# Final output stage: token-major residual add with per-token RMS scale, new PSUM bank rotation and semaphores

A Trainium2 kernel in raw Bass, reviewed for correctness before it was run.

## The reference

~~~python
import math
import jax
import jax.numpy as jnp
from jax import lax
import numpy as np
D_MODEL = 2048
BATCH = 1
SEQ = 512
DEPTH = 2
DEC_BATCH = 8
DEC_SEQ = 1
PAST_LEN = 512
PAGE_SIZE = 128
N_META = 16
NORM_EPS = 1e-6
POOL_WIDTH = D_MODEL // 2
POOL_WINDOWS = (2, 4, 8, 16)
POOL_GROUP = POOL_WIDTH // len(POOL_WINDOWS)
POOL_CTX = max(POOL_WINDOWS) - 1
ATTN_WIDTH = D_MODEL // 2
DA_HEADS = 8
DA_VDIM = ATTN_WIDTH // DA_HEADS
DA_QKDIM = DA_VDIM // 2
DA_SCALE = DA_QKDIM ** -0.5
ROT_DIM = DA_QKDIM // 4
ROPE_THETA = 500000.0
LAMBDA_INIT = 0.8 - 0.6 * math.exp(-0.3 * 0)
Q_BLOCK = 128
EVEN_SPLITS = [POOL_WIDTH, 2 * POOL_WIDTH, 2 * POOL_WIDTH + ATTN_WIDTH,
               2 * POOL_WIDTH + 2 * ATTN_WIDTH, 2 * POOL_WIDTH + 3 * ATTN_WIDTH]
EVEN_IN = 2 * POOL_WIDTH + 4 * ATTN_WIDTH
GLA_HEADS = 4
GLA_KW = D_MODEL // 2
GLA_VW = D_MODEL
GLA_KDIM = GLA_KW // GLA_HEADS
GLA_VDIM = GLA_VW // GLA_HEADS
GLA_RANK = 16
GLA_TAU = 16.0
GLA_CHUNK = 64
ODD_SPLITS = [GLA_KW, 2 * GLA_KW, 2 * GLA_KW + GLA_VW, 2 * GLA_KW + 2 * GLA_VW]
ODD_IN = 2 * GLA_KW + 2 * GLA_VW + GLA_RANK
kernel_name = 'meta_pool_diffattn_gla_decode_step'
def rms_norm(x, g):
    xf = x.astype(jnp.float32)
    y = xf * lax.rsqrt(jnp.mean(xf * xf, axis=-1, keepdims=True) + NORM_EPS)
    return (y * g.astype(jnp.float32)).astype(x.dtype)
def partial_rope(x, positions):
    half = ROT_DIM // 2
    inv = jnp.power(ROPE_THETA, -jnp.arange(half, dtype=jnp.float32) * 2.0 / ROT_DIM)
    ang = positions.astype(jnp.float32)[:, None] * inv[None, :]
    cos = jnp.cos(ang)[None, :, None, None, :]
    sin = jnp.sin(ang)[None, :, None, None, :]
    xf = x.astype(jnp.float32)
    x1 = xf[..., :half]
    x2 = xf[..., half:ROT_DIM]
    out = jnp.concatenate([x1 * cos - x2 * sin, x2 * cos + x1 * sin, xf[..., ROT_DIM:]], axis=-1)
    return out.astype(x.dtype)
def multiscale_pool(u, prev, positions):
    T = u.shape[1]
    ext = jnp.concatenate([prev.astype(u.dtype), u], axis=1)
    cs = jnp.cumsum(ext.astype(jnp.float32), axis=1)
    cs = jnp.pad(cs, ((0, 0), (1, 0), (0, 0)))
    means = []
    for gi, w in enumerate(POOL_WINDOWS):
        c0, c1 = gi * POOL_GROUP, (gi + 1) * POOL_GROUP
        hi = cs[:, POOL_CTX + 1:POOL_CTX + 1 + T, c0:c1]
        lo = cs[:, POOL_CTX + 1 - w:POOL_CTX + 1 - w + T, c0:c1]
        cnt = jnp.minimum(w, positions + 1).astype(jnp.float32)
        means.append((hi - lo) / cnt[None, :, None])
    mean = jnp.concatenate(means, axis=-1)
    return (mean - u.astype(jnp.float32)).astype(u.dtype), ext[:, -POOL_CTX:]
def diff_attn_prompt(q, k, v, lam):
    B, L = q.shape[0], q.shape[1]
    n_blk = -(-L // Q_BLOCK)
    pad = n_blk * Q_BLOCK - L
    qb = jnp.pad(q, ((0, 0), (0, pad), (0, 0), (0, 0), (0, 0)))
    qb = qb.reshape(B, n_blk, Q_BLOCK, DA_HEADS, 2, DA_QKDIM).transpose(1, 0, 2, 3, 4, 5)
    starts = jnp.arange(n_blk, dtype=jnp.int32) * Q_BLOCK
    key_pos = jnp.arange(L, dtype=jnp.int32)
    def block(args):
        q_blk, start = args
        q_pos = start + jnp.arange(Q_BLOCK, dtype=jnp.int32)
        s = jnp.einsum('bqhmd,bkhmd->bhmqk', q_blk, k).astype(jnp.float32) * DA_SCALE
        s = jnp.where(key_pos[None, :] <= q_pos[:, None], s, -jnp.inf)
        p = jax.nn.softmax(s, axis=-1)
        pd = p[:, :, 0] - lam * p[:, :, 1]
        return jnp.einsum('bhqk,bkhe->bqhe', pd.astype(v.dtype), v)
    o = lax.map(block, (qb, starts))
    return o.transpose(1, 0, 2, 3, 4).reshape(B, n_blk * Q_BLOCK, DA_HEADS, DA_VDIM)[:, :L]
def diff_attn_sample(q, k, v, k_past, v_past, lam):
    S = q.shape[1]
    P = k_past.shape[1]
    s_past = jnp.einsum('bqhmd,bkhmd->bhmqk', q, k_past).astype(jnp.float32)
    s_new = jnp.einsum('bqhmd,bkhmd->bhmqk', q, k).astype(jnp.float32)
    s_new = jnp.where(jnp.tril(jnp.ones((S, S), dtype=bool)), s_new, -jnp.inf)
    p = jax.nn.softmax(jnp.concatenate([s_past, s_new], axis=-1) * DA_SCALE, axis=-1)
    pd = (p[:, :, 0] - lam * p[:, :, 1]).astype(v.dtype)
    return (jnp.einsum('bhqk,bkhe->bqhe', pd[..., :P], v_past)
            + jnp.einsum('bhqk,bkhe->bqhe', pd[..., P:], v))
def even_layer(h, positions, pool_prev, kv_past, pre_g, post_g, w_in, pool_w, pool_scale,
               lq1, lk1, lq2, lk2, subln_g, w_out):
    B, T, _ = h.shape
    z = rms_norm(h, pre_g) @ w_in
    u, pool_gate, q, k, v, attn_gate = jnp.split(z, EVEN_SPLITS, axis=-1)
    d, pool_state = multiscale_pool(u, pool_prev, positions)
    pool_out = jnp.einsum('btgc,gcd->btgd', d.reshape(B, T, len(POOL_WINDOWS), POOL_GROUP), pool_w)
    pool_out = pool_out.reshape(B, T, POOL_WIDTH) * pool_scale
    q = partial_rope(q.reshape(B, T, DA_HEADS, 2, DA_QKDIM), positions)
    k = partial_rope(k.reshape(B, T, DA_HEADS, 2, DA_QKDIM), positions)
    v = v.reshape(B, T, DA_HEADS, DA_VDIM)
    lam = (jnp.exp(jnp.sum(lq1.astype(jnp.float32) * lk1.astype(jnp.float32)))
           - jnp.exp(jnp.sum(lq2.astype(jnp.float32) * lk2.astype(jnp.float32))) + LAMBDA_INIT)
    if kv_past is None:
        o = diff_attn_prompt(q, k, v, lam)
    else:
        o = diff_attn_sample(q, k, v, kv_past[0], kv_past[1], lam)
    o = rms_norm(o, subln_g) * (1.0 - LAMBDA_INIT)
    mix = jnp.concatenate([pool_out * jax.nn.silu(pool_gate),
                           o.reshape(B, T, ATTN_WIDTH) * jax.nn.silu(attn_gate)], axis=-1)
    h = h + rms_norm(mix @ w_out, post_g)
    return h, k.reshape(B, T, DA_HEADS, 2 * DA_QKDIM), v, pool_state
def gla_scan(q, k, v, g, s0, chunk):
    B, T = q.shape[0], q.shape[1]
    n = T // chunk
    def to_chunks(a):
        return a.reshape(B, n, chunk, GLA_HEADS, a.shape[-1]).transpose(1, 0, 3, 2, 4)
    causal = jnp.tril(jnp.ones((chunk, chunk), dtype=bool))[:, :, None]
    def step(state, xs):
        qc, kc, vc, gc = xs
        b = jnp.cumsum(gc, axis=2)
        o_inter = jnp.einsum('bhtd,bhde->bhte', qc * jnp.exp(b), state)
        decay = jnp.exp(jnp.where(causal, b[:, :, :, None, :] - b[:, :, None, :, :], -jnp.inf))
        scores = jnp.einsum('bhtsd,bhsd->bhts', qc[:, :, :, None, :] * decay, kc)
        o = o_inter + jnp.einsum('bhts,bhse->bhte', scores, vc)
        b_last = b[:, :, -1:, :]
        state = (jnp.exp(b_last[:, :, 0, :])[..., None] * state
                 + jnp.einsum('bhsd,bhse->bhde', kc * jnp.exp(b_last - b), vc))
        return state, o
    state, o = lax.scan(step, s0.astype(jnp.float32),
                        (to_chunks(q), to_chunks(k), to_chunks(v), to_chunks(g)))
    o = o.transpose(1, 0, 3, 2, 4).reshape(B, T, GLA_HEADS, GLA_VDIM)
    return o, state
def odd_layer(h, s0, has_meta, pre_g, post_g, w_in, wa2, ba, norm_g, w_out):
    B, T, _ = h.shape
    z = rms_norm(h, pre_g) @ w_in
    q, k, v, gate, lr = jnp.split(z, ODD_SPLITS, axis=-1)
    q = q.reshape(B, T, GLA_HEADS, GLA_KDIM) * (GLA_KDIM ** -0.5)
    k = k.reshape(B, T, GLA_HEADS, GLA_KDIM)
    v = v.reshape(B, T, GLA_HEADS, GLA_VDIM)
    g = jax.nn.log_sigmoid((lr @ wa2 + ba).astype(jnp.float32)) / GLA_TAU
    g = g.reshape(B, T, GLA_HEADS, GLA_KDIM)
    if has_meta:
        o_m, st = gla_scan(q[:, :N_META], k[:, :N_META], v[:, :N_META], g[:, :N_META], s0, N_META)
        o_r, st = gla_scan(q[:, N_META:], k[:, N_META:], v[:, N_META:], g[:, N_META:], st, GLA_CHUNK)
        o = jnp.concatenate([o_m, o_r], axis=1)
    else:
        o, st = gla_scan(q, k, v, g, s0, T)
    o = rms_norm(o.astype(h.dtype), norm_g).reshape(B, T, GLA_VW) * jax.nn.silu(gate)
    h = h + rms_norm(o @ w_out, post_g)
    return h, st
def setup_inputs(seed: int = 0) -> dict:
    key = jax.random.key(seed)
    ks = jax.random.split(key, 32)
    f32 = jnp.float32
    n_pages = PAST_LEN // PAGE_SIZE
    n_used = DEC_BATCH * n_pages
    n_phys = n_used + max(1, n_used // 4)
    nrm = lambda i, shape, s: jax.random.normal(ks[i], shape, f32) * s
    gain = lambda i, n: 1.0 + 0.02 * jax.random.normal(ks[i], (n,), f32)
    page_table = jax.random.permutation(ks[6], n_phys)[:n_used].reshape(DEC_BATCH, n_pages).astype(jnp.int32)
    return {
        'x_prompt': nrm(0, (BATCH, SEQ, D_MODEL), 1.0),
        'x_sample': nrm(1, (DEC_BATCH, DEC_SEQ, D_MODEL), 1.0),
        'cache_k': nrm(2, (n_phys, PAGE_SIZE, DA_HEADS, 2 * DA_QKDIM), 1.0),
        'cache_v': nrm(3, (n_phys, PAGE_SIZE, DA_HEADS, DA_VDIM), 1.0),
        'state_pool': nrm(4, (DEC_BATCH, POOL_CTX, POOL_WIDTH), 1.0),
        'state_gla': nrm(5, (DEC_BATCH, GLA_HEADS, GLA_KDIM, GLA_VDIM), 1.0),
        'page_table': page_table,
        'meta_tokens': nrm(7, (N_META, D_MODEL), 1.0),
        'pre_norm_0': gain(8, D_MODEL),
        'post_norm_0': gain(9, D_MODEL),
        'w_in_0': nrm(10, (D_MODEL, EVEN_IN), D_MODEL ** -0.5),
        'pool_w_0': nrm(11, (len(POOL_WINDOWS), POOL_GROUP, POOL_GROUP), POOL_GROUP ** -0.5),
        'pool_scale_0': gain(12, POOL_WIDTH),
        'lambda_q1_0': nrm(13, (DA_QKDIM,), 0.1),
        'lambda_k1_0': nrm(14, (DA_QKDIM,), 0.1),
        'lambda_q2_0': nrm(15, (DA_QKDIM,), 0.1),
        'lambda_k2_0': nrm(16, (DA_QKDIM,), 0.1),
        'subln_0': gain(17, DA_VDIM),
        'w_out_0': nrm(18, (POOL_WIDTH + ATTN_WIDTH, D_MODEL), (POOL_WIDTH + ATTN_WIDTH) ** -0.5),
        'pre_norm_1': gain(19, D_MODEL),
        'post_norm_1': gain(20, D_MODEL),
        'w_in_1': nrm(21, (D_MODEL, ODD_IN), D_MODEL ** -0.5),
        'gla_wa2_1': nrm(22, (GLA_RANK, GLA_KW), GLA_RANK ** -0.5),
        'gla_ba_1': nrm(23, (GLA_KW,), 0.01),
        'gla_norm_1': gain(24, GLA_VDIM),
        'w_out_1': nrm(25, (GLA_VW, D_MODEL), GLA_VW ** -0.5),
    }
def reference(x_prompt, x_sample, cache_k, cache_v, state_pool, state_gla, page_table, meta_tokens,
              pre_norm_0, post_norm_0, w_in_0, pool_w_0, pool_scale_0, lambda_q1_0, lambda_k1_0,
              lambda_q2_0, lambda_k2_0, subln_0, w_out_0,
              pre_norm_1, post_norm_1, w_in_1, gla_wa2_1, gla_ba_1, gla_norm_1, w_out_1):
    B = x_prompt.shape[0]
    Bd, S = x_sample.shape[0], x_sample.shape[1]
    meta = jnp.broadcast_to(meta_tokens[None].astype(x_prompt.dtype), (B, N_META, D_MODEL))
    h_p = jnp.concatenate([meta, x_prompt], axis=1)
    L = h_p.shape[1]
    pos_p = jnp.arange(L, dtype=jnp.int32)
    pos_s = PAST_LEN + jnp.arange(S, dtype=jnp.int32)
    n_pages = page_table.shape[1]
    k_past = cache_k[page_table].reshape(Bd, n_pages * PAGE_SIZE, DA_HEADS, 2, DA_QKDIM)
    v_past = cache_v[page_table].reshape(Bd, n_pages * PAGE_SIZE, DA_HEADS, DA_VDIM)
    h_s = x_sample
    for layer in range(DEPTH):
        if layer % 2 == 0:
            pool_zero = jnp.zeros((B, POOL_CTX, POOL_WIDTH), h_p.dtype)
            h_p, k_new_p, v_new_p, pool_new_p = even_layer(
                h_p, pos_p, pool_zero, None, pre_norm_0, post_norm_0, w_in_0, pool_w_0, pool_scale_0,
                lambda_q1_0, lambda_k1_0, lambda_q2_0, lambda_k2_0, subln_0, w_out_0)
            h_s, k_new_s, v_new_s, pool_new_s = even_layer(
                h_s, pos_s, state_pool, (k_past, v_past), pre_norm_0, post_norm_0, w_in_0, pool_w_0,
                pool_scale_0, lambda_q1_0, lambda_k1_0, lambda_q2_0, lambda_k2_0, subln_0, w_out_0)
        else:
            s_zero = jnp.zeros((B, GLA_HEADS, GLA_KDIM, GLA_VDIM), jnp.float32)
            h_p, gla_new_p = odd_layer(h_p, s_zero, True, pre_norm_1, post_norm_1, w_in_1,
                                       gla_wa2_1, gla_ba_1, gla_norm_1, w_out_1)
            h_s, gla_new_s = odd_layer(h_s, state_gla, False, pre_norm_1, post_norm_1, w_in_1,
                                       gla_wa2_1, gla_ba_1, gla_norm_1, w_out_1)
    gla_new_p = gla_new_p.astype(state_gla.dtype)
    gla_new_s = gla_new_s.astype(state_gla.dtype)
    return (h_p[:, N_META:], h_s, k_new_p, v_new_p, pool_new_p, gla_new_p,
            k_new_s, v_new_s, pool_new_s, gla_new_s)
_drawn_inputs = setup_inputs
def setup_inputs(seed=0):
    import zlib
    import numpy as np
    out = dict(_drawn_inputs(seed))
    spreads = {}
    factors = {'post_norm_0': 2.733,
     'pool_scale_0': 3.887,
     'subln_0': 4.21,
     'post_norm_1': 4.969,
     'gla_ba_1': 8.0,
     'gla_norm_1': 5.005}
    for name, (base, spread) in spreads.items():
        noise = np.random.default_rng([zlib.crc32(name.encode()), seed]).standard_normal(out[name].shape)
        drawn = base * np.exp(spread * noise) if base else spread * noise
        out[name] = jnp.asarray(drawn.astype(out[name].dtype))
    for name, factor in factors.items():
        out[name] = (out[name] * factor).astype(out[name].dtype)
    return out
~~~

## The kernel before

This version passed the check below.

Parts that the change does not touch are left out, as marked.

~~~python
from contextlib import ExitStack
import numpy as np
import concourse.bass as bass
from concourse import mybir
F32 = mybir.dt.float32
F32R = mybir.dt.float32r
I32 = mybir.dt.int32
ALU = mybir.AluOpType
ACT = mybir.ActivationFunctionType
AX = mybir.AxisListType
P = 128
D = 2048
KT = D // P
HC = KT // 2
META, SEQ, NB = 16, 512, 8
TP = META + SEQ
T = TP + NB
TH = T // 2
TT = 4
TAIL = TP - TT * P
TB = T - TT * P
EPS = 1e-6
NH, PAIRS = 8, 4
PAGE, NPG = 128, 4
SCALE = 64 ** -0.5
LAM_INIT = 0.2
CTX = 15
GH, GK, GV, RANK, TAU = 4, 256, 512, 16, 16.0
SUB = 32
PRE0, POST0, PRE1, POST1, PSC, BA, GN, SUBG, SUBG8 = 0, 16, 32, 48, 64, 72, 80, 84, 85
C_U, C_PG, C_Q, C_K, C_V, C_AG = (1024 * i for i in range(6))
G_Q, G_K, G_V, G_G, G_LR = 0, 1024, 2048, 4096, 6144
KOFF = [0, 32, 96, 192]
KLEN = 320
PHYS = 40
RESULT_DVE = [16, 18]
RESULT_ACT = [i for i in range(20) if i not in RESULT_DVE]
TILE_ORDER = [0, 4, 1, 2, 3]
SS_COLS = [(0, TP // 2), (TP // 2, TP), (TP, T)]
class Signal:
    def __init__(self, sem, phases, by=1):
        self.sem, self.by, self.start, self.names, start = sem, by, {}, {}, 0
        for phase, names, times in phases:
            self.start[phase], self.names[phase] = start, list(names)
            start += len(names) * times
    def at(self, phase, name, i=0):
        names = self.names[phase]
        return self.sem, (i * len(names) + (self.start[phase] + names.index(name) + 1)) * self.by
    def before(self, phase, name, i=0):
        names = self.names[phase]
        return self.sem, (i * len(names) + (self.start[phase] + names.index(name))) * self.by
KB = 4
KEY_FETCH = {12: [0, 1], 13: [2, 3], 16: [4], 17: [5, 6], 18: [7]}
QUERY_FETCH = {14: [0, 1, 2, 3], 16: [4], 17: [5, 6], 18: [7]}
VALUE_FETCH = {19: [0, 1], 20: [2, 3], 23: [4, 5, 6, 7]}
KEY_SUM = {11: [0], 12: [1], 13: [2, 3], 14: [4, 5], 15: [6, 7]}
PAIR_TILES = ["qA", "kA", "qB", "kB", "vA", "gA", "vB", "gB", "u0", "u1", "p0", "p1"]
PAIR_PLAN = {
# ... lines 59 to 65 left out
HEAD_LINKS = 14
PAIR_LINKS_ACT, HEAD_LINKS_ACT = 8, 12
HEAD_TILES = ["v0", "v1", "v2", "v3", "q0", "q1", "k0", "k1", "g0", "g1", "g2", "g3"]
HEAD_PLAN = {
# ... lines 70 to 74 left out
PAIR_OPS = [x for s in range(24) for x in PAIR_PLAN.get(s, "").split()]
HEAD_OPS = [x for s in range(24) for x in HEAD_PLAN.get(s, "").split()]
PAIR_JOBS = [x for x in PAIR_OPS if x not in [f"S{t}{h}" for t in range(5) for h in "AB"]]
HEAD_JOBS = [x for x in HEAD_OPS if x[0] != "B"]
JOBS = {"pair": PAIR_JOBS, "head": HEAD_JOBS}
BY_ACT = {"pair": [j for j in PAIR_JOBS if j[:2] in ("KT", "VT", "SS", "UT", "SN")],
          "head": [j for j in HEAD_JOBS if j[:2] in ("VT", "OC", "SS")]}
BY_DVE = {p: [j for j in JOBS[p] if j not in BY_ACT[p]] for p in JOBS}
ATTN = [f"{t}A" for t in range(5)] + ["0B", "1B", "s"] + [f"{t}B" for t in range(2, 5)]
SCORES = [x for x in ATTN if x != "s"]
N_OUT0 = len(PAIR_TILES) * PAIRS
N_LR = N_OUT0 + KT
N_HEAD = N_LR + 1
N_OUT1 = N_HEAD + len(HEAD_TILES) * GH
X_SPLIT = {"in0": 0, "out0": KT, "in1": 2 * KT, "out1": 3 * KT}
X_ORDER = {"in0": list(range(KT)), "out0": [0, 1, 2, 3, 4, 5, 8, 9, 10, 11, 12, 13, 6, 14, 15, 7],
# ... lines 91 to 124 left out
def build(nc, A, O, n_both, n_first, n_second):
    y_prompt, y_sample, k_prompt, v_prompt, pool_prompt, gla_prompt, k_sample, v_sample, pool_sample, gla_sample = O
    ctx = ExitStack()
    with ctx:
        def sb(name, shape, dt=F32, where=ctx):
            return where.enter_context(nc.sbuf_tensor(name, shape, dt))
        def sem(name):
            return ctx.enter_context(nc.semaphore(name))
        h_dram = nc.dram_tensor("h_residual", [2, KT, P, T], F32, kind="Internal").ap()
        q_dram = nc.dram_tensor("q_sample_rows", [PAIRS, NB, 2 * P], F32, kind="Internal").ap()
        sn_dram = nc.dram_tensor("new_key_scores", [PAIRS, NB, 4], F32, kind="Internal").ap()
        vs_dram = nc.dram_tensor("v_sample_rows", [GH, NB, GV], F32, kind="Internal").ap()
# ... lines 137 to 152 left out
        proj = [ctx.enter_context(nc.psum_tensor(f"proj{i}", [P, 2, 512], F32)) for i in range(2)]
        score = ctx.enter_context(nc.psum_tensor("score", [P, 1024], F32))
        scratch = [ctx.enter_context(nc.psum_tensor(f"scratch{i}", [P, 512], F32)) for i in range(2)]
        banks = [proj[0][:, 0, :], proj[0][:, 1, :], proj[1][:, 0, :], proj[1][:, 1, :],
                 score[:, 0:512], score[:, 512:1024], scratch[0][:], scratch[1][:]]
        s_const, s_rows = sem("s_const"), sem("s_rows")
        s_tok, s_diag = sem("s_tok"), sem("s_diag")
        s_xin = [sem(f"s_xin{i}") for i in range(5)]
        s_xt = sem("s_xt")
        s_xd, s_xa = sem("s_xd"), sem("s_xa")
        s_raw = [sem("s_raw0"), sem("s_raw1")]
        s_hi, s_lo = sem("s_hi"), sem("s_lo")
        s_tile = sem("s_tile")
        s_evac = sem("s_evac")
        s_xhi, s_x = sem("s_xhi"), sem("s_x")
        s_sq, s_acc = sem("s_sq"), sem("s_acc")
        s_ss, s_rstd = sem("s_ss"), sem("s_rstd")
        s_hst, s_hld = sem("s_hst"), sem("s_hld")
        s_yt, s_hn = sem("s_yt"), sem("s_hn")
        s_yout = [sem("s_yout"), sem("s_yout_first")]
        s_fT, s_fd2, s_fa2 = sem("s_fT"), sem("s_fd2"), sem("s_fa2")
        s_lam, s_v = sem("s_lam"), sem("s_v")
        s_a, s_vc = sem("s_a"), sem("s_vc")
        s_full = sem("s_full")
        s_fd, s_fa = sem("s_fd"), sem("s_fa")
        s_store = sem("s_store")
        full = Signal(s_full, [("pair", PAIR_JOBS, PAIRS), ("head", HEAD_JOBS, GH)])
        free_d = Signal(s_fd, [("credit", "ab", 1), ("pair", BY_DVE["pair"], PAIRS), ("head", BY_DVE["head"], GH)])
        free_a = Signal(s_fa, [("credit", "ab", 1), ("pair", BY_ACT["pair"], PAIRS), ("head", BY_ACT["head"], GH)])
        def freed(phase, job, i):
            return (free_a if job in BY_ACT[phase] else free_d).at(phase, job, i)
        def freed_back(phase, job, i):
            sig = free_a if job in BY_ACT[phase] else free_d
            names = sig.names[phase]
            return sig.sem, i * len(names) + (sig.start[phase] + names.index(job) + 1 - len(names))
        def bank_of(phase, job):
            return scratch[JOBS[phase].index(job) % 2]
        class Chain:
            def __init__(self, sem, eng):
# ... lines 192 to 321 left out
        w_in0, w_out0, w_in1, w_out1 = A["w_in_0"], A["w_out_0"], A["w_in_1"], A["w_out_1"]
        eps, one = stat[:, 0:1], stat[:, 1:2]
        score2 = score[:].rearrange("p (b n) -> p b n", b=2)
        sq_of = [tzf, tef]
        def tile_at(buf, i, a=0, b=T):
            return buf[:, bass.ds(i, 1), a:b].rearrange("p o t -> p (o t)")
        def wchunk(w, col, kc, width=P):
            return w[kc * HC * P:(kc + 1) * HC * P, bass.ds(col, width)].rearrange("(k p) n -> p k n", p=P)
        def pair_col(i, g):
            base = {"q": C_Q, "k": C_K, "v": C_V, "g": C_AG, "u": C_U, "p": C_PG}[PAIR_TILES[i][0]]
            return (g + 1) * 256 + (base + P * (PAIR_TILES[i][1] in "B1") - 256)
        def head_col(i, s):
            kind, j = HEAD_TILES[i][0], int(HEAD_TILES[i][1])
            base, step = {"q": (G_Q, GK), "k": (G_K, GK), "v": (G_V, GV), "g": (G_G, GV)}[kind]
            return (s + 1) * step + (base + P * j - step)
        def y_buffer(i):
            i %= 15
            return wraw[:, i // 2, 4 * (i % 2):4 * (i % 2) + 4, :] if i < 4 else ybuf[:, i - 4]
        def residual_added(k):
            return s_hn, KT + k + 1
        def result_read(i):
            return (s_fd2, RESULT_DVE.index(i) + 1) if i in RESULT_DVE else (s_fa2, RESULT_ACT.index(i) + 1)
        block = ctx.enter_context(nc.Block())
        @block.sync
        def _(sp):
            def load(n, kc, w, col, width=P):
                src = wchunk(w, col, kc, width)
                sp.wait_ge(s_lo, 2 * n + kc + 1)
                sp.dma_start(wraw[:, kc, :, 0:width], src).then_inc(s_raw[kc], 16)
            xp, xs, mt = A["x_prompt"][0], A["x_sample"].rearrange("b s d -> (b s) d"), A["meta_tokens"]
            sp.dma_start(both[:], A["both"]).then_inc(s_const, 16)
            sp.dma_start(xin[0][0:META, :], mt).then_inc(s_xin[0], 16)
            sp.dma_start(xin[0][META:P, :], xp[0:P - META, :]).then_inc(s_xin[0], 16)
            sp.dma_start(xin[4][0:TAIL, :], xp[SEQ - TAIL:SEQ, :]).then_inc(s_xin[4], 16)
            sp.dma_start(xin[4][TAIL:TB, :], xs).then_inc(s_xin[4], 16)
            for name, r, n in (("pre_norm_0", PRE0, 16), ("post_norm_0", POST0, 16), ("pre_norm_1", PRE1, 16),
                               ("post_norm_1", POST1, 16), ("pool_scale_0", PSC, 8), ("gla_ba_1", BA, 8),
                               ("gla_norm_1", GN, 4), ("subln_0", SUBG, 1)):
                sp.dma_start(rows[r:r + n, :], A[name].rearrange("(k p) -> k p", p=P)).then_inc(s_rows, 16)
            for tt in range(1, TT):
                sp.dma_start(xin[tt][:], xp[tt * P - META:(tt + 1) * P - META, :]).then_inc(s_xin[tt], 16)
            load(0, 0, w_in0, pair_col(0, 0))
            load(0, 1, w_in0, pair_col(0, 0))
# ... lines 365 to 375 left out
            def pair(g, skip=0):
# ... lines 377 to 386 left out
                for c in range(skip, 24):
# ... lines 388 to 406 left out
                    if skip and c == 5:
                        sp.dma_start(h_dram[0].rearrange("k p t -> p k t"), mix[:]).then_inc(s_hst, 16)
                    if c == 13:
                        dst = sn_dram[bass.ds(g, 1)].rearrange("o b c -> (o b) c")
                        sp.wait_ge(s_snr, g + 2)
                        sp.dma_start(dst, small2[TAIL:TB, 0:4]).then_inc(s_sns, 16)
                    if c == 14:
                        src = sn_dram[bass.ds(g, 1)].rearrange("o b (c e) -> (o b c) e", e=1)
# ... lines 415 to 425 left out
            for kc in range(2):
                load(N_LR, kc, w_in1, G_LR, RANK)
            def head(s):
                for c in range(24):
                    load(N_HEAD + c // 2 + 12 * s, c % 2, w_in1, head_col(c // 2, s))
                    if c == 2:
                        sp.wait_ge(s_hn, KT)
                        src = A["gla_wa2_1"][:, bass.ds((s + 1) * GK - GK, GK)]
                        sp.wait_ge(*freed_back("head", "G11", s))
                        sp.dma_start(wa2[:], src).then_inc(s_wa2, 16)
            with sp.Fori(0, GH) as s:
                head(s)
            with sp.Fori(0, KT // 2) as i:
                out_proj(N_OUT1, w_out1, i)
            yp, ys = y_prompt[0], y_sample.rearrange("b s d -> (b s) d")
            for i in range(20):
                kq, tt, buf = i // 5, i % 5, y_buffer(i)
                f = slice(kq * 512, (kq + 1) * 512)
                sp.wait_ge(*result_read(i))
                cut = lambda a, b: buf[a:b].rearrange("p k e -> p (k e)")
                if tt == 0:
                    sp.dma_start(yp[0:P - META, f], cut(META, P)).then_inc(s_yout[i < 5], 16)
                elif tt < TT:
                    sp.dma_start(yp[tt * P - META:(tt + 1) * P - META, f], cut(0, P)).then_inc(s_yout[i < 5], 16)
                else:
                    sp.dma_start(yp[SEQ - TAIL:SEQ, f], cut(0, TAIL)).then_inc(s_yout[i < 5], 16)
                    sp.dma_start(ys[:, f], cut(TAIL, TB)).then_inc(s_yout[i < 5], 16)
            sp.wait_ge(s_yout[0], 16 * 18)
            sp.wait_ge(s_yout[1], 16 * 6)
            sp.wait_ge(s_store, 16)
            sp.wait_ge(s_hst, 16 + 16 * KT)
        @block.gpsimd
        def _(pool):
            def lo(c, slot, width=P):
                kc = slot % 2
                pool.wait_ge(s_hi, c + 1)
                pool.tensor_tensor(wlo[:, slot, :, 0:width], wraw[:, kc, :, 0:width],
                                   whi[:, slot, :, 0:width].bitcast(F32), ALU.subtract).then_inc(s_lo, 1)
            def accumulate(r, j, k):
                pool.wait_ge(s_sq, (r - 1) * KT + k + 1)
                if isinstance(k, int) and k == 0:
                    pool.tensor_copy(acc[:], sq_of[j]).then_inc(s_acc, 1)
                else:
                    pool.wait_ge(s_acc, (r - 1) * KT + k)
                    pool.tensor_tensor(acc[:], acc[:], sq_of[j], ALU.add).then_inc(s_acc, 1)
            pool.sem_inc(s_lo, 2)
            lo(0, 0)
# ... lines 473 to 476 left out
            with pool.Fori(0, PAIRS) as g:
                pair(g)
            def out_proj(r, n0, i, par, last=False, narrow=False):
                n, slot = n0 + 2 * i + par, (2 * (n0 + par) + 2) % 4
                if not last:
# ... lines 482 to 494 left out
            with pool.Fori(0, GH) as s:
                for c in range(24):
                    lo(24 * s + 2 * N_HEAD + c + 2, (2 * N_HEAD + c + 2) % 4)
                    if c == 22:
                        pool.wait_ge(s_gsq, 2 * s + 1)
                        for x, y in ((gq[:, 0, 0:TP], gq[:, 1, 0:TP]), (gk[:, 0, 0:TP], gk[:, 1, 0:TP])):
                            pool.tensor_tensor(x, x, y, ALU.add).then_inc(s_gadd, 1)
                        pool.wait_ge(s_gadd, 3 * s + 2)
                        pool.tensor_tensor(gq[:, 0, 0:TP], gq[:, 0, 0:TP], gk[:, 0, 0:TP], ALU.add).then_inc(s_gadd, 1)
            for par in range(2):
                out_proj(3, N_OUT1, 0, par)
# ... lines 506 to 511 left out
        def _(act):
# ... lines 513 to 517 left out
            def square(r, j, k, src, ready=None):
                if not (isinstance(k, int) and r == 1 and k < 2):
                    act.wait_ge(s_acc, (r - 1) * KT + k - 1)
                act.activation(sq_of[j] if src.shape[1] == T else (tz, te)[j][:], src, ACT.Square).then_inc(s_sq, 1)
            def finish_rms(r):
                act.wait_ge(s_ss, r + 1)
                chain.link(act.activation(rstd[:], score2[:, :, 0:TH], ACT.Ln, scale=1.0 / D, bias=eps))
                act.activation(rstd[:], rstd[:], ACT.Exp, scale=-0.5).then_inc(s_rstd, 1)
            act.preload_act_table_set("natural_log_exp_and_others")
            act.wait_ge(s_init, 1)
# ... lines 528 to 532 left out
            for i in range(1, 20, 2):
                tt, kq = TILE_ORDER[i // 4], i % 4
                w = P if tt < TT else TB
                if kq == 1:
                    act.wait_ge(s_xin[tt], 32 if tt in (0, 4) else 16)
                    act.activation(squares[tt][0:w], xin[tt][0:w, :], ACT.Square, accum_out=stat[0:w, 2 + tt:3 + tt]).then_inc(s_tok, 1)
                act.wait_ge(s_xt, i + 1)
                act.copy(mix[:, 4 * kq:4 * kq + 4, tt * P:tt * P + w],
                         banks[i % 8].rearrange("p (k t) -> p k t", k=4)[:, :, 0:w]).then_inc(s_xa, 1)
                if i == 17:
                    act.wait_ge(s_tok, 5)
                    chain.link(act.activation(stat[:, 2:7], stat[:, 2:7], ACT.Ln, scale=1.0 / D, bias=eps))
                    act.activation(stat[:, 8:13], stat[:, 2:7], ACT.Exp, scale=-0.5).then_inc(s_tok, 1)
            split(0, 0, 0)
            act.wait_ge(s_xd, 10)
            act.wait_ge(s_xa, 10)
            act.wait_ge(s_cols, 1)
            for k in range(KT):
                act.activation(xhi[:, k, :], mix[:, k, :], ACT.Copy, scale=cols[:, PRE0 + k:PRE0 + k + 1]).then_inc(s_xhi, 1)
                if k == HC - 1:
                    split(0, 1, 0)
            act.wait_ge(s_lam, 1)
            act.activation(lam[:, 6:8], lam[:, 4:6], ACT.Exp).then_inc(s_lam, 1)
            def sigmoid(phase, name, n, i):
                act.wait_ge(s_evac, n + 3)
                chain.link(act.activation(te[:], tz[:], ACT.Exp, scale=-1.0))
                chain.link(act.activation(te[:], te[:], ACT.Ln, bias=one))
                act.activation(te[:], te[:], ACT.Exp, scale=-1.0).then_inc(sigmoid_ready.sem, 1)
            def x_hi(stage, a, b):
                for i in range(a, b):
# ... lines 563 to 710 left out
            act.wait_ge(s_hst, 16 + 16 * KT)
            def head(s, last_head=False):
                n0 = N_HEAD + 12 * s
                def decay_logs(j):
# ... lines 715 to 718 left out
                    chain.link(act.activation(tef, tef, ACT.Exp, scale=-1.0))
                    act.activation(tef, tef, ACT.Ln, bias=one).then_inc(s_ga, 1)
                def decays(c):
                    c0, w = c * P, P if c < TT else TAIL
# ... lines 723 to 731 left out
                def decay_start(c):
                    c0, w = c * P, P if c < TT else TAIL
                    act.activation(ed[:, :, 0:w], gb[:, :, c0:c0 + w], ACT.Exp, scale=1.0 / TAU).then_inc(ed_exp.sem, 1)
                def o_rows(c):
                    c0, w = c * P, P if c < TT else TAIL
                    act.wait_ge(*full.at("head", f"OC{c}", s))
                    act.copy(og[:, :, c0:c0 + w], bank_of("head", f"OC{c}")[:, 0:4 * w].rearrange("p (v t) -> p v t", v=4)).then_inc(s_fa, 1)
                def v_rows(j):
                    act.wait_ge(*full.at("head", f"VT0{j}", s))
                    act.copy(gv[:, 0:TT, j * P:(j + 1) * P], bank_of("head", f"VT0{j}")[:].rearrange("p (t e) -> p t e", t=TT)).then_inc(s_fa, 1)
                    act.wait_ge(*full.at("head", f"VT1{j}", s))
                    act.copy(gv[0:TB, TT, j * P:(j + 1) * P], bank_of("head", f"VT1{j}")[0:TB, 0:P]).then_inc(s_fa, 1)
                def fetch_s(b):
                    i = b % 2
# ... lines 746 to 759 left out
                for c in range(24):
# ... lines 761 to 764 left out
                    if c == 4:
                        act.wait_ge(s_refs, s + 1)
                        act.activation(elast[:], lastr[:], ACT.Exp)
                        act.activation(eg[:], gb[:, :, TP:T], ACT.Exp, scale=1.0 / TAU).then_inc(s_last, 1)
                    if c in (2, 4, 6, 8): v_rows((c - 2) // 2)
                    if c == 9:
                        act.wait_ge(*free_a.at("head", "VT13", s))
                        act.dma_start(vs_dram[bass.ds(s, 1)].rearrange("o b v -> (o b) v"), gv[TAIL:TB, TT, :]).then_inc(s_vs, 16)
                        decays(0)
                    if c == 10:
# ... lines 775 to 811 left out
                    x_hi("out1", 5, 7)
                r = ek[:].rearrange("p j t -> p (j t)")[:, 0:T]
                for a, (lo_t, hi_t) in enumerate(SS_COLS):
                    act.wait_ge(*full.at("head", f"SS{a}", s))
                    act.activation(r[:, lo_t:hi_t], bank_of("head", f"SS{a}")[:, 0:hi_t - lo_t], ACT.Ln, scale=1.0 / GV, bias=eps).then_inc(s_fa, 1)
                act.wait_ge(*free_a.at("head", "SS2", s))
                act.activation(r, r, ACT.Exp, scale=-0.5).then_inc(ro_ready.sem, 1)
            with act.Fori(0, GH - 1) as s:
                chain.enter(s, HEAD_LINKS_ACT)
                head(s)
                chain.leave(GH - 1)
            head(GH - 1, last_head=True)
            x_hi("out1", 7, KT)
            act.wait_ge(s_gout, 16 * GH + 1)
            act.wait_ge(s_sout[0], 64 * GH + 1)
            act.wait_ge(s_sout[1], 64 * GH + 1)
            fetch_h(1)
            out_stage(3, N_OUT1, False)
            finish_rms(3)
            for i in RESULT_ACT:
                w = P if i % 5 < TT else TB
                act.wait_ge(s_fT, i + 1)
                if i >= 15:
                    act.wait_ge(s_yout[1], 16 * 6)
                act.copy(y_buffer(i)[0:w], banks[i % 8].rearrange("p (k e) -> p k e", k=4)[0:w]).then_inc(s_fa2, 1)
        @block.tensor
        def _(pe):
            def matmul(out, lhsT, rhs, start=True, stop=True):
                return pe.matmul(out, lhsT, rhs, start=start, stop=stop, skip_group_check=True)
            def transpose(out, x):
                return pe.transpose(out, x, ident[0:x.shape[0], 0:x.shape[0]])
            def chunk(n, par, kc):
                if kc == 0:
                    pe.wait_ge(s_evac, n + 1)
                pe.wait_ge(s_lo, 2 * n + kc + 3)
                slot = 2 * par + kc
                for a in range(2):
                    for k in range(HC):
                        x = slice(a * TH, (a + 1) * TH)
                        kt = kc * HC + k
                        out = proj[par][:, a, 0:TH]
                        matmul(out, wlo[:, slot, k, :], xhi[:, kt, x], start=kt == 0, stop=False)
                        matmul(out, whi[:, slot, k, :], xlo[:, kt, x], start=False, stop=False)
# ... lines 855 to 857 left out
            def first_tile(n, par, stage):
                pe.wait_ge(s_evac, n + 1)
                for i, kt in enumerate(X_ORDER[stage]):
                    kc, k = kt // HC, kt % HC
# ... lines 862 to 871 left out
                last.then_inc(s_tile, 1)
            def sum_squares(r):
                pe.wait_ge(s_acc, KT * r - 1)
                for a in range(2):
                    matmul(score2[:, a, 0:TH], ones, acc[:, a * TH:(a + 1) * TH], stop=False)
                pe.wait_ge(s_sq, KT * r)
                for a in range(2):
                    last = matmul(score2[:, a, 0:TH], ones, te[:, a, :], start=False)
                last.then_inc(s_ss, 1)
                pe.wait_ge(s_ss, r + 1)
                pe.sem_inc(s_acc, 1)
            pe.wait_ge(s_const, 16)
            for i in range(20):
                tt, kq = TILE_ORDER[i // 4], i % 4
                w = P if tt < TT else TB
                if kq == 0:
                    pe.wait_ge(s_xin[tt], 32 if tt in (0, 4) else 16)
                if i == 7:
                    pe.wait_ge(s_rows, 16 * 8)
                    transpose(banks[7][:, 0:85], rows[:, :]).then_inc(s_v, 1)
                    pe.wait_ge(s_cols, 1)
                if i >= 8:
# ... lines 894 to 900 left out
            for a in range(2):
                last = matmul(score2[:, a, 0:TH], ones, tz[:, a, :])
            last.then_inc(s_ss, 1)
            def pair(g):
                n0 = 12 * g
# ... lines 906 to 915 left out
                def run(op):
# ... lines 917 to 939 left out
                    if kind in ("RQ", "RK"):
                        a = int(op[2])
                        pe.wait_ge(s_c0, 96)
                        pe.wait_ge(s_evac, n0 + 2 * hb + (kind == "RK") + 3)
                        done(matmul(out[:, 0:TH], rot, tz[:, a, :]))
                    elif kind == "KT":
# ... lines 946 to 953 left out
                    elif kind == "VT":
                        pe.wait_ge(s_evac, n0 + 4 + 2 * hb + 3)
                        if op[2] == "0":
                            for t in range(TT):
# ... lines 958 to 1054 left out
            pe.wait_ge(s_rstd, 2)
            pe.wait_ge(s_evac, N_HEAD + 1)
            pe.wait_ge(*free_a.before("head", BY_ACT["head"][0], 0))
            pe.wait_ge(*free_d.before("head", BY_DVE["head"][0], 0))
            pe.wait_ge(s_lo, 2 * N_LR + 4)
            for k in range(KT):
                pe.wait_ge(s_sq, KT + k + 1)
                for a in range(2):
                    last = matmul(score2[:, a, 0:TH], ones, (tz, te)[k % 2][:, a, :], start=k == 0, stop=k == KT - 1)
                last.then_inc(s_acc, 1)
                pe.wait_ge(s_x, X_SPLIT["in1"] + k + 1)
                w = (k // HC, k % HC)
# ... lines 1067 to 1080 left out
            last.then_inc(s_tile, 1)
            pe.wait_ge(s_acc, 2 * KT)
            pe.sem_inc(s_ss, 1)
            def head(s):
# ... lines 1085 to 1095 left out
                def run(op):
# ... lines 1097 to 1113 left out
                    elif kind == "VT":
                        j = int(op[3])
                        pe.wait_ge(s_evac, n0 + j + 3)
                        if op[2] == "0":
                            for t in range(TT):
# ... lines 1119 to 1155 left out
                        for v in range(4):
                            last = matmul(out[:, v * NB:(v + 1) * NB], srow[:, v * P:(v + 1) * P], fold)
                        done(last)
                    elif kind == "SS":
                        lo_t, hi_t = SS_COLS[int(op[2])]
                        if op == "SS2":
                            pe.wait_ge(s_gadd2, 2 * s + 2)
                        else:
                            pe.wait_ge(s_gadd, 3 * s + 3)
                        done(matmul(out[:, 0:hi_t - lo_t], ones, gq[:, 0, lo_t:hi_t]))
                    else:
                        raise ValueError(op)
                for c in range(2 if s == 0 else 0, 24):
                    chunk(n0 + c // 2, (1 + c // 2) % 2, c % 2)
                    for op in (HEAD_PLAN.get(1, "") + " " if s == 0 and c == 2 else "").split() + HEAD_PLAN.get(c, "").split():
                        run(op)
            for s in range(GH):
                head(s)
            out_proj(N_OUT1, "out1")
            sum_squares(3)
            for i in range(20):
                kq, tt = i // 5, i % 5
                w = P if tt < TT else TB
                if tt == 0:
                    for k in range(4 * kq, 4 * kq + 4):
                        pe.wait_ge(*residual_added(k))
                if i == 0:
                    pe.wait_ge(s_rstd, 4)
                if i >= 8:
                    pe.wait_ge(*result_read(i - 8))
                for k in range(4):
                    last = transpose(banks[i % 8][0:w, k * P:(k + 1) * P], mix[:, 4 * kq + k, tt * P:tt * P + w])
                last.then_inc(s_fT, 1)
        @block.vector
        def _(dve):
            chain = Chain(s_vc, dve)
            link = chain.link
            def evac(n, par, dst, scale=None):
                dve.wait_ge(s_tile, n + 3)
                src = proj[par][:, :, 0:TH]
                if scale is None:
                    dve.tensor_tensor(dst, src, rstd[:], ALU.mult).then_inc(s_evac, 1)
                else:
                    dve.scalar_tensor_tensor(out=dst, in0=src, scalar=scale, in1=rstd[:], op0=ALU.mult, op1=ALU.mult).then_inc(s_evac, 1)
                dve.wait_ge(s_evac, n + 3)
            def x_lo(stage, a, b, scale_col=None):
                for i in range(a, b):
                    k = X_ORDER[stage][i]
                    dve.wait_ge(s_xhi, X_SPLIT[stage] + i + 1)
                    if scale_col is None:
                        dve.tensor_tensor(xlo[:, k, :], mix[:, k, :], xhi[:, k, :].bitcast(F32), ALU.subtract).then_inc(s_x, 1)
                    else:
                        dve.scalar_tensor_tensor(out=xlo[:, k, :], in0=mix[:, k, :], scalar=cols[:, scale_col + k:scale_col + k + 1],
# ... lines 1209 to 1214 left out
            for i in range(0, 20, 2):
# ... lines 1216 to 1218 left out
                dve.tensor_copy(mix[:, 4 * kq:4 * kq + 4, tt * P:tt * P + w],
                                banks[i % 8].rearrange("p (k t) -> p k t", k=4)[:, :, 0:w]).then_inc(s_xd, 1)
                if i == 4:
                    dve.wait_ge(s_v, 1)
# ... lines 1223 to 1229 left out
            last.then_inc(s_diag, 1)
            dve.wait_ge(s_ss, 1)
            dve.tensor_copy(rstd[:], score2[:, :, 0:TH]).then_inc(s_rstd, 1)
            x_lo("in0", 0, KT, PRE0)
            dve.wait_ge(s_c0, 96)
            dve.tensor_copy(maskr[:, 0, :], ident)
            dve.tensor_copy(maskr[:, 1, :], causal).then_inc(s_maskr, 1)
            link(dve.tensor_tensor(lam4[:, 0:3:2, :], lam4[:, 0:3:2, :], lam4[:, 1:4:2, :], ALU.mult))
            dve.tensor_reduce(lam[:, 4:6], lam4[:, 0:3:2, :], AX.X, ALU.add).then_inc(s_lam, 1)
            dve.memset(qblk[:], 0.0)
            dve.memset(pds[:], 0.0)
# ... lines 1241 to 1246 left out
            link(dve.memset(lam[:, 0:1], 1.0))
            dve.wait_ge(s_rstd, 1)
            def pair(g):
                n0 = 12 * g
# ... lines 1251 to 1278 left out
                def combine(t, hb):
                    dve.wait_ge(*exp_done.at("pair", f"{t}{'AB'[hb]}", g))
                    if t < TT:
# ... lines 1282 to 1285 left out
                        dve.scalar_tensor_tensor(out=pd[:, 0:n], in0=prob[:, 1, 0:n], scalar=small[:, 9:10], in1=prob[:, 0, 0:n],
                                                 op0=ALU.mult, op1=ALU.add).then_inc(pd_ready.sem, 1)
                    else:
                        r = 2 * TAIL
# ... lines 1290 to 1500 left out
            def head(s, last_head=False):
# ... lines 1502 to 1563 left out
                def update(c):
                    for j in range(2):
# ... lines 1566 to 1569 left out
                        else:
                            dve.scalar_tensor_tensor(out=state[:, j, :], in0=state[:, j, :], scalar=elast[:, j, c:c + 1], in1=src[:],
                                                     op0=ALU.mult, op1=ALU.add).then_inc(s_fd, 1)
                def new_state(b):
                    i = b % 2
# ... lines 1575 to 1580 left out
                for c in range(24):
# ... lines 1582 to 1625 left out
                    if c == 23:
                        dve.wait_ge(s_so, 8 * s + 8)
                        dve.tensor_copy(srow, score[:, 0:GV]).then_inc(s_srow, 1)
                        if last_head:
                            x_lo("out1", 0, 2)
# ... lines 1631 to 1635 left out
                dve.wait_ge(s_gsq, 2 * s + 2)
                dve.tensor_tensor(gq[:, :, TP:T], gq[:, :, TP:T], gk[:, :, TP:T], ALU.add).then_inc(s_gadd2, 1)
                dve.wait_ge(s_gadd2, 2 * s + 1)
                dve.tensor_tensor(gq[:, 0, TP:T], gq[:, 0, TP:T], gq[:, 1, TP:T], ALU.add).then_inc(s_gadd2, 1)
                gate(3)
                if last_head:
# ... lines 1642 to 1644 left out
                for v in range(4):
                    link(dve.scalar_tensor_tensor(out=og[:, v, :], in0=og[:, v, :], scalar=cols[:, GN + v:GN + v + 1], in1=r, op0=ALU.mult, op1=ALU.mult))
                    m = tile_at(mix, 4 * s + v)
                    last = dve.tensor_tensor(m, m, og[:, v, :], ALU.mult)
                    if v < 3:
                        link(last)
                        if last_head:
                            dve.sem_inc(s_mix, 1)
                            x_lo("out1", 7 + v, 8 + v)
                last.then_inc(s_head, 1)
                dve.wait_ge(s_head, s + 1)
            with dve.Fori(0, GH - 1) as s:
                chain.enter(s, HEAD_LINKS)
                head(s)
                chain.leave(GH - 1)
            head(GH - 1, last_head=True)
            dve.sem_inc(s_mix, 1)
            x_lo("out1", 10, KT)
            out_stage(3, N_OUT1, POST1)
            dve.wait_ge(s_rstd, 4)
            for k in range(KT + 1):
                if k < KT:
                    scaled(1, k)
                if k >= 1:
                    add_residual(1, k - 1)
            for i in RESULT_DVE:
                w = P if i % 5 < TT else TB
                dve.wait_ge(s_fT, i + 1)
                if i >= 15:
                    dve.wait_ge(s_yout[1], 16 * 6)
                dve.tensor_copy(y_buffer(i)[0:w], banks[i % 8].rearrange("p (k e) -> p k e", k=4)[0:w]).then_inc(s_fd2, 1)
_INS = ["x_prompt", "x_sample", "cache_k", "cache_v", "state_pool", "state_gla", "page_table", "meta_tokens",
        "pre_norm_0", "post_norm_0", "w_in_0", "pool_w_0", "pool_scale_0", "lambda_q1_0", "lambda_k1_0",
        "lambda_q2_0", "lambda_k2_0", "subln_0", "w_out_0", "pre_norm_1", "post_norm_1", "w_in_1",
        "gla_wa2_1", "gla_ba_1", "gla_norm_1", "w_out_1"]
_OUTS = [(1, SEQ, D), (NB, 1, D), (1, TP, NH, P), (1, TP, NH, P), (1, CTX, 1024), (1, GH, GK, GV),
         (NB, 1, NH, P), (NB, 1, NH, P), (NB, CTX, 1024), (NB, GH, GK, GV)]
def kernel(**inputs):
    import numpy as _np
    import concourse.bacc as _bacc
    from concourse.bass_utils import run_bass_kernel_spmd as _run
    nc = _bacc.Bacc("TRN2", target_bir_lowering=False, num_devices=1, dynamic_dma_scratch_size=1024)
    arrays, aps = {}, {}
    tables = constants()
    for name, a in [(n, inputs[n]) for n in _INS] + list(zip(("both", "first", "lower"), tables)):
        a = _np.ascontiguousarray(a)
        arrays[f"in_{name}"] = a
        aps[name] = nc.dram_tensor(f"in_{name}", a.shape, mybir.dt.from_np(a.dtype), kind="ExternalInput").ap()
    outs = [nc.dram_tensor(f"out_{i}", s, F32, kind="ExternalOutput").ap() for i, s in enumerate(_OUTS)]
# ... lines 1694 to 1697 left out
~~~

## The change

The last RMS norm and residual add move from channel-major tiles to token-major output tiles. TensorE sums the squares per token into five columns of `score`, and ScalarE turns them into a per-token scale in `stat[:, 8:13]`. Transposes of the residual `hbuf` can start before the norm is known; ScalarE copies them into the output buffers. VectorE then does one multiply-add per output tile from the transposed projection, which replaces the two full passes over `mix`, the broadcast `rstd` and the separate result copies.

~~~diff
--- before.py
+++ after.py
@@ -32,10 +32,8 @@
 G_Q, G_K, G_V, G_G, G_LR = 0, 1024, 2048, 4096, 6144
 KOFF = [0, 32, 96, 192]
 KLEN = 320
 PHYS = 40
-RESULT_DVE = [16, 18]
-RESULT_ACT = [i for i in range(20) if i not in RESULT_DVE]
 TILE_ORDER = [0, 4, 1, 2, 3]
 SS_COLS = [(0, TP // 2), (TP // 2, TP), (TP, T)]
 class Signal:
     def __init__(self, sem, phases, by=1):
@@ -169,9 +167,9 @@
         s_ss, s_rstd = sem("s_ss"), sem("s_rstd")
         s_hst, s_hld = sem("s_hst"), sem("s_hld")
         s_yt, s_hn = sem("s_yt"), sem("s_hn")
         s_yout = [sem("s_yout"), sem("s_yout_first")]
-        s_fT, s_fd2, s_fa2 = sem("s_fT"), sem("s_fd2"), sem("s_fa2")
+        s_fH, s_hc, s_fT, s_res, s_zero = sem("s_fH"), sem("s_hc"), sem("s_fT"), sem("s_res"), sem("s_zero")
         s_lam, s_v = sem("s_lam"), sem("s_v")
         s_a, s_vc = sem("s_a"), sem("s_vc")
         s_full = sem("s_full")
         s_fd, s_fa = sem("s_fd"), sem("s_fa")
@@ -336,12 +334,12 @@
             return (s + 1) * step + (base + P * j - step)
         def y_buffer(i):
             i %= 15
             return wraw[:, i // 2, 4 * (i % 2):4 * (i % 2) + 4, :] if i < 4 else ybuf[:, i - 4]
-        def residual_added(k):
-            return s_hn, KT + k + 1
-        def result_read(i):
-            return (s_fd2, RESULT_DVE.index(i) + 1) if i in RESULT_DVE else (s_fa2, RESULT_ACT.index(i) + 1)
+        def pieces(i):
+            two = [(scratch[0][:], scratch[1][:]), (proj[1][:, 0, :], proj[1][:, 1, :]),
+                   (proj[0][:, 0, :], proj[0][:, 1, :]), (score[:, 0:512], score[:, 512:1024])]
+            return two[i % 4]
         block = ctx.enter_context(nc.Block())
         @block.sync
         def _(sp):
             def load(n, kc, w, col, width=P):
@@ -440,9 +438,9 @@
             yp, ys = y_prompt[0], y_sample.rearrange("b s d -> (b s) d")
             for i in range(20):
                 kq, tt, buf = i // 5, i % 5, y_buffer(i)
                 f = slice(kq * 512, (kq + 1) * 512)
-                sp.wait_ge(*result_read(i))
+                sp.wait_ge(s_res, i + 1)
                 cut = lambda a, b: buf[a:b].rearrange("p k e -> p (k e)")
                 if tt == 0:
                     sp.dma_start(yp[0:P - META, f], cut(META, P)).then_inc(s_yout[i < 5], 16)
                 elif tt < TT:
@@ -826,15 +824,21 @@
             act.wait_ge(s_sout[0], 64 * GH + 1)
             act.wait_ge(s_sout[1], 64 * GH + 1)
             fetch_h(1)
             out_stage(3, N_OUT1, False)
-            finish_rms(3)
-            for i in RESULT_ACT:
+            def turned_h(i):
                 w = P if i % 5 < TT else TB
-                act.wait_ge(s_fT, i + 1)
+                act.wait_ge(s_fH, i + 1)
                 if i >= 15:
                     act.wait_ge(s_yout[1], 16 * 6)
-                act.copy(y_buffer(i)[0:w], banks[i % 8].rearrange("p (k e) -> p k e", k=4)[0:w]).then_inc(s_fa2, 1)
+                act.copy(y_buffer(i)[0:w], pieces(i)[1][0:w].rearrange("p (k e) -> p k e", k=4)).then_inc(s_hc, 1)
+            for i in range(2):
+                turned_h(i)
+            act.wait_ge(s_ss, 4)
+            chain.link(act.activation(stat[:, 2:7], score[:, 0:5], ACT.Ln, scale=1.0 / D, bias=eps))
+            act.activation(stat[:, 8:13], stat[:, 2:7], ACT.Exp, scale=-0.5).then_inc(s_rstd, 1)
+            for i in range(2, 20):
+                turned_h(i)
         @block.tensor
         def _(pe):
             def matmul(out, lhsT, rhs, start=True, stop=True):
                 return pe.matmul(out, lhsT, rhs, start=start, stop=stop, skip_group_check=True)
@@ -1170,23 +1174,42 @@
                     for op in (HEAD_PLAN.get(1, "") + " " if s == 0 and c == 2 else "").split() + HEAD_PLAN.get(c, "").split():
                         run(op)
             for s in range(GH):
                 head(s)
+            pe.wait_ge(s_zero, 1)
             out_proj(N_OUT1, "out1")
-            sum_squares(3)
-            for i in range(20):
+            def token_sums(src, start):
+                for tt in range(TT + 1):
+                    w = P if tt < TT else TB
+                    last = matmul(score[0:w, tt:tt + 1], src[:, tt * P:tt * P + w], ones[:, 0:1], start=start and tt == 0, stop=not start)
+                return last
+            def turned(bank, i, src):
                 kq, tt = i // 5, i % 5
                 w = P if tt < TT else TB
-                if tt == 0:
-                    for k in range(4 * kq, 4 * kq + 4):
-                        pe.wait_ge(*residual_added(k))
-                if i == 0:
+                for k in range(4):
+                    last = transpose(bank[0:w, k * P:(k + 1) * P], src[:, 4 * kq + k, tt * P:tt * P + w])
+                return last
+            pe.wait_ge(s_acc, 3 * KT - 1)
+            token_sums(acc, True)
+            pe.wait_ge(s_hld, 32)
+            for i in range(2):
+                if i == 1:
+                    pe.wait_ge(s_evac, N_OUT1 + KT + 1)
+                turned(pieces(i)[1], i, hbuf).then_inc(s_fH, 1)
+            pe.wait_ge(s_sq, 3 * KT)
+            token_sums(tef, False).then_inc(s_ss, 1)
+            for i in range(20):
+                if i in (2, 15):
+                    pe.wait_ge(s_evac, N_OUT1 + KT + 2)
+                if i == 3:
                     pe.wait_ge(s_rstd, 4)
-                if i >= 8:
-                    pe.wait_ge(*result_read(i - 8))
-                for k in range(4):
-                    last = transpose(banks[i % 8][0:w, k * P:(k + 1) * P], mix[:, 4 * kq + k, tt * P:tt * P + w])
-                last.then_inc(s_fT, 1)
+                if i >= 2:
+                    if i >= 4:
+                        pe.wait_ge(s_hc, i - 3)
+                    turned(pieces(i)[1], i, hbuf).then_inc(s_fH, 1)
+                if i >= 4:
+                    pe.wait_ge(s_res, i - 3)
+                turned(pieces(i)[0], i, mix).then_inc(s_fT, 1)
         @block.vector
         def _(dve):
             chain = Chain(s_vc, dve)
             link = chain.link
@@ -1659,21 +1682,19 @@
                 chain.leave(GH - 1)
             head(GH - 1, last_head=True)
             dve.sem_inc(s_mix, 1)
             x_lo("out1", 10, KT)
+            dve.memset(score[:, 0:5], 0.0).then_inc(s_zero, 1)
             out_stage(3, N_OUT1, POST1)
             dve.wait_ge(s_rstd, 4)
-            for k in range(KT + 1):
-                if k < KT:
-                    scaled(1, k)
-                if k >= 1:
-                    add_residual(1, k - 1)
-            for i in RESULT_DVE:
-                w = P if i % 5 < TT else TB
+            for i in range(20):
+                tt = i % 5
+                w = P if tt < TT else TB
+                y, h = pieces(i)
                 dve.wait_ge(s_fT, i + 1)
-                if i >= 15:
-                    dve.wait_ge(s_yout[1], 16 * 6)
-                dve.tensor_copy(y_buffer(i)[0:w], banks[i % 8].rearrange("p (k e) -> p k e", k=4)[0:w]).then_inc(s_fd2, 1)
+                dve.wait_ge(s_hc, i + 1)
+                dve.scalar_tensor_tensor(out=y_buffer(i)[0:w], in0=y[0:w].rearrange("p (k e) -> p k e", k=4), scalar=stat[0:w, 8 + tt:9 + tt],
+                                         in1=y_buffer(i)[0:w], op0=ALU.mult, op1=ALU.add).then_inc(s_res, 1)
 _INS = ["x_prompt", "x_sample", "cache_k", "cache_v", "state_pool", "state_gla", "page_table", "meta_tokens",
         "pre_norm_0", "post_norm_0", "w_in_0", "pool_w_0", "pool_scale_0", "lambda_q1_0", "lambda_k1_0",
         "lambda_q2_0", "lambda_k2_0", "subln_0", "w_out_0", "pre_norm_1", "post_norm_1", "w_in_1",
         "gla_wa2_1", "gla_ba_1", "gla_norm_1", "w_out_1"]
~~~

## The check

The check is the build for the chip, then a run in the instruction-level simulator with its race detector on. The run must end, and the outputs must be finite and agree with the reference within bounds. The ways it can end:

A. it passes
B. a data race: two accesses to the same memory (SBUF, PSUM or DRAM) that nothing orders, a PSUM bank conflict among them
C. a semaphore race: a wait that different increments can meet, or an increment or clear that is not ordered with a wait and can change what the wait sees
D. deadlock or hang: instructions wait on each other for ever, whether the build finds the cycle, the simulator stops, or the run times out
E. NaN or inf turns up in an output or on the way
F. wrong values: finite, but they differ from the reference by more than the check allows
G. a read of memory that was never written or still holds another tile's data, or an access out of bounds
H. the build refuses the kernel: no space, an operand or instruction that the hardware rules do not allow, or a check of the builder such as low-precision accumulation
I. the chip stops the program with an error

## The review, before the run

**Per-token sums in `score`.**
- VectorE clears `score[:, 0:5]` after its last read of the bank (`tensor_copy(srow, score[:, 0:GV])`, itself behind `s_so`). TensorE waits for `s_zero` before `out_proj`.
- That wait comes after every `x_lo("out1")`. The code shown makes neither VectorE nor ScalarE wait on an `out1` tile before that point, so it only delays.
- `token_sums(acc, True)` starts only at tt=0, where w=128, so the written bits of the whole bank are cleared in all four quadrants. Columns 1 to 4 overwrite, and the `tef` pass adds. This is the pattern the Trainium skill's "PSUM — Partial Sum Buffer" page allows: one first matmul per bank, disjoint columns.
- The transposes between the two passes go to `scratch[1]` and `proj[1][:, 1, :]`, so they do not clear these bits.
- Column 4 has only TB = 536 − 512 = 24 rows. Rows 24 to 127 keep the memset zero, so `Ln(0 + eps)` is finite, and VectorE reads only `stat[0:w]`.

**Norm semaphores.**
- `s_acc`: 16 + 16 + 15 = 47 = `3 * KT - 1`. `s_sq`: 48. Tile k=15 has odd parity, so its squares are in `tef`.
- The dropped `sem_inc(s_acc, 1)` has no later waiter in view.
- `s_ss` goes 3 to 4 and `s_rstd` goes 3 to 4, matching all waits. The Ln to Exp step keeps its `chain.link`.

**Evacuation counts.**
- `evac(n)` leaves `s_evac` at n+3. N_OUT1 = 113, so tile 127 uses `proj[1]` and gives N_OUT1+17 = `N_OUT1 + KT + 1`. Tile 128 uses `proj[0]` and gives `N_OUT1 + KT + 2`.
- The early i=1 transpose into `proj[1]` waits for the first value, and i=2 into `proj[0]` waits for the second. `s_acc` 47 and `s_sq` 48 also cover ScalarE's squares if those read `proj`.
- The mix transposes for i=0 and i=1 read k=0 to 3, ready by the first wait. k=15 is first read at i=15, after the second.

**Bank rotation, period four.**
- Each index has one bank for the projection and one for the residual. ScalarE and VectorE therefore read different banks.
- Reuse at i waits for `s_hc >= i-3` and `s_res >= i-3`, exactly the completion of index i−4.
- Index 3 takes `score` only after `s_rstd` reaches 4, so after ScalarE has read the sums.
- `scratch[1]` was last read before `ro_ready`, hence before the last `x_lo`, whose increment TensorE should take in the first `out1` tile.

**Output buffers.**
- ScalarE writes tile i, and VectorE waits for `s_hc >= i+1` and updates in place. SP waits for `s_res >= i+1` before its DMA.
- Indices 15 to 19 reuse buffers 0 to 4. ScalarE first waits for `s_yout[1] >= 96`, all six DMAs of the first five tiles. VectorE inherits that order through `s_hc`.
- `y_buffer(0..3)` is `wraw`. GpSimd's last read is covered: the final chunk waits for `s_lo` = 260 before TensorE raises `s_fH`.

**Deadlock.** The early ScalarE copies need `s_fH` 1 and 2, which need squares, the `s_acc` sums, the `s_hld` load and evacuations, all already issued. TensorE at i=4 needs residual copy 0 and result 0, whose inputs were signalled earlier. No cycle.

**Shapes and operands.** y and h views are both `[w, 4, 128]`. The VectorE operation has one PSUM tensor input, an SBUF tensor and a per-token scalar. The 1-column fp32 matmul has K=128, M=w.

**Numerics.** Scale per token, then residual add, in fp32: the same formula, provided `out_stage(..., POST1)` already applies the gain, as its argument suggests.

**Least trusted.** `hbuf` and `fetch_h` are out of view. `pe.wait_ge(s_hld, 32)` is right if each fetch is one DMA adding 16. The new reads need `hbuf` as `[P, KT, T]` and not sharing bytes with `ybuf`, because `hbuf` is now read until i=19. The 11-tile `ybuf` supplemented by `wraw` suggests separate space.

A 86%, B 5%, C 1%, D 2%, E 1%, F 2%, G 1%, H 2%, I 0%.

Forecast: A.

## The result

The version passed the check. It also gave the right result on a Trainium2 chip.

## An earlier try

An earlier version of this change gave wrong values:

~~~text
output 0 (1, 512, 2048): relative error 2.312e+00 (under 2e-2 is asked for); farthest at (0, 295, 1179): 94.45479583740234 for 18.21355438232422
output 1 (8, 1, 2048): relative error 1.126e-05 (under 2e-2 is asked for); farthest at (3, 0, 314): -5.171453475952148 for -5.171830177307129
output 2 (1, 528, 8, 128): relative error 6.094e-07 (under 2e-2 is asked for); farthest at (0, 465, 1, 1): 1.8893530368804932 for 1.8893678188323975
output 3 (1, 528, 8, 128): relative error 5.401e-07 (under 2e-2 is asked for); farthest at (0, 309, 3, 56): -2.545891046524048 for -2.5458860397338867
output 4 (1, 15, 1024): relative error 5.363e-07 (under 2e-2 is asked for); farthest at (0, 1, 407): -2.7513253688812256 for -2.7513222694396973
output 5 (1, 4, 256, 512): relative error 1.070e-05 (under 2e-2 is asked for); farthest at (0, 3, 241, 304): -16.653308868408203 for -16.653535842895508
output 6 (8, 1, 8, 128): relative error 6.052e-07 (under 2e-2 is asked for); farthest at (1, 0, 0, 73): 1.7352523803710938 for 1.7352488040924072
output 7 (8, 1, 8, 128): relative error 5.726e-07 (under 2e-2 is asked for); farthest at (0, 0, 4, 9): -2.7062599658966064 for -2.7062630653381348
[cut]
~~~

From that version to this one:

~~~diff
--- before.py
+++ after.py
@@ -1174,19 +1174,19 @@
                     for op in (HEAD_PLAN.get(1, "") + " " if s == 0 and c == 2 else "").split() + HEAD_PLAN.get(c, "").split():
                         run(op)
             for s in range(GH):
                 head(s)
             pe.wait_ge(s_zero, 1)
             out_proj(N_OUT1, "out1")
             def token_sums(src, start):
                 for tt in range(TT + 1):
                     w = P if tt < TT else TB
-                    last = matmul(score[0:w, tt:tt + 1], src[:, tt * P:tt * P + w], ones[:, 0:1], start=start, stop=not start)
+                    last = matmul(score[0:w, tt:tt + 1], src[:, tt * P:tt * P + w], ones[:, 0:1], start=start and tt == 0, stop=not start)
                 return last
             def turned(bank, i, src):
                 kq, tt = i // 5, i % 5
                 w = P if tt < TT else TB
                 for k in range(4):
                     last = transpose(bank[0:w, k * P:(k + 1) * P], src[:, 4 * kq + k, tt * P:tt * P + w])
                 return last
             pe.wait_ge(s_acc, 3 * KT - 1)
             token_sums(acc, True)
~~~

## Why

**The per-token sums are the place a run decides.** The first pass of `token_sums` writes five columns of one bank and the second pass adds to them. The line is `start=start and tt == 0`. Only the first matmul of the first pass starts a group.

The Trainium skill's "PSUM — Partial Sum Buffer" page says that such a start clears the written bits, not the data, over the whole 2 KiB bank in each 32-partition quadrant the output touches. At `tt == 0`, `w` is 128, so all four quadrants are cleared. Columns 1 to 4 then find clear bits and overwrite. The `tef` pass finds set bits and adds.

**The earlier try differed by that one expression**, `start=start`, and gave wrong values. There each column's start cleared the bits of the columns before it:

- Columns 0 to 2 lost their bits everywhere.
- Column 3 kept its bits in partitions 32 to 127, because the last start had `w` = 24 and touched only the lowest quadrant.
- Column 4 came last and kept its bits.

Where the bit was clear, the second pass replaced the sum of 15 tiles with the squares of the last tile alone. That leaves about one sixteenth of the sum, so the scale is about four times too large.

The tool text fits. Output 0 is farthest off at token 295, which is position 311 with the 16 meta tokens. That is `tt` = 2, a column that lost its sum, and 94.45 stands where 18.21 belongs. Output 1, the samples, sits in rows 16 to 23 of `tt` = 4 and is right to 1.126e-05. The errors printed are finite, and the message as shown names no other fault.

**Nothing else may start a group in that bank between the passes.** The transposes issued there, two calls of `turned` with four each, use `pieces(0)[1]` and `pieces(1)[1]`, which are `scratch[1]` and `proj[1][:, 1, :]`. The sums' bank is `pieces(3)[0]`, and TensorE reaches it only after `if i == 3:` / `pe.wait_ge(s_rstd, 4)`, so ScalarE has read the sums by then. A rotation that put this bank first would risk the sums (not run).

**The rows that no matmul names are covered by the memset.** `dve.memset(score[:, 0:5], 0.0)` precedes the sums through `s_zero`. Column 4 has sums in 24 rows only, yet ScalarE reads all 128 rows of `score[:, 0:5]`. With zero there, `Ln` sees `eps`. VectorE takes only `stat[0:w, 8 + tt:9 + tt]`. What happens without the memset was not run.

**Projection banks are free in time.** N_OUT1 is 113, and tile n leaves `s_evac` at n + 3. Tile 127 gives 130, the value of `N_OUT1 + KT + 1`. Tile 128 gives 131, the value of `N_OUT1 + KT + 2`. The first guards the second early transpose and the second guards i = 2. A value one lower could let a transpose write a bank that VectorE still reads, unless a wait on the squares happens to cover it (not run).

**Rotation and output buffers.** Banks repeat every four indices, and `pe.wait_ge(s_hc, i - 3)` and `pe.wait_ge(s_res, i - 3)` name exactly index i − 4. ScalarE fills the output buffer and VectorE updates it after `dve.wait_ge(s_hc, i + 1)`. The DMA follows `sp.wait_ge(s_res, i + 1)`. For i ≥ 15 ScalarE waits for 96 on `s_yout[1]`, which is the six DMAs of the first five tiles. VectorE has dropped its own wait and gets the order through `s_hc`.

**Not settled.** The bodies of `fetch_h` and `out_stage` and the place of `hbuf` are among the lines left out. That they fit is known from the pass and the chip run, not from the code shown. How much slack each wait has was not run.

## On a chip

A simulator pass leaves open whether its written-bit rule matches the silicon, which the PSUM skill page describes as one bit per quadrant and column, with no error raised when one group clears another's bits. It also leaves open timing that the race detector does not model. Here the version was also run on a Trainium2 chip and gave the right result, which supports the written-bit rule for this kernel. One right run does not rule out every timing.

## The review in hindsight

The review forecast A, and it was right. The step that decided it was "`token_sums(acc, True)` starts only at tt=0, where w=128, so the written bits of the whole bank are cleared in all four quadrants", together with the check that the interleaved transposes go to other banks. The earlier try confirms this as the sensitive place: with a start on every column the values were wrong.

The review gave its least trust to `hbuf` and `fetch_h`, which it could not see. Of the code it could see, the `start` expression was the one shown to break by a change of a few characters. The review explained why the line works but did not say what a start per column would do. Its remark that the 11-tile `ybuf` "suggests separate space" for `hbuf` is a guess rather than a check, and it marked it as unproven.

## What to carry to other kernels

When several accumulating columns share one PSUM bank and are filled in more than one pass, count the group starts per bank and quadrant, not per column. While any of the columns is still to be added to, a later start in the same bank and quadrant clears the others' bits, so look for one, and check that a first start has covered each quadrant used later. Also check that nothing issued between the passes, transposes included, starts a group in the same bank. A mistake can give finite wrong sums with no error, and the column started last can still be right, so an output that agrees does not clear the others.
